# A change to a kernel

A Trainium2 kernel in Tile. Each change is traced through the code before it is run; then its result is given, and at the end why.

## The inputs

From the reference program:

~~~python
D_MODEL = 2048
BATCH = 1
SEQ = 256
DEPTH = 1
DEC_BATCH = 8
DEC_SEQ = 4
PAST_LEN = 2048
PAGE_SIZE = 128
CONV_DIM = D_MODEL // 2
CONV_GROUPS = 8
CONV_WIDTH = 3
SG_DIM = D_MODEL // 2
SG_GROUPS = 8
SG_HEAD = SG_DIM // SG_GROUPS
CHUNK = 128
D_FF = -(-8 * D_MODEL // (3 * 256)) * 256
N_MOD = 6
EPS = 1e-6
IN_SPLITS = (CONV_DIM, CONV_DIM, CONV_DIM, SG_DIM, SG_DIM, D_MODEL, D_MODEL)
IN_COLS = sum(IN_SPLITS)
kernel_name = "hybrid_shortconv_gmlp_decoder_step"
_drawn_inputs = setup_inputs
def setup_inputs(seed: int = 0) -> dict:
    key = jax.random.key(seed)
    ks = jax.random.split(key, 24)
    nrm = lambda k, shape, scale: jax.random.normal(k, shape, jnp.float32) * scale
    L = DEPTH
    return {
        "x_prompt": nrm(ks[0], (BATCH, SEQ, D_MODEL), 1.0),
        "x_sample": nrm(ks[1], (DEC_BATCH, DEC_SEQ, D_MODEL), 1.0),
        "state_conv": nrm(ks[2], (L, DEC_BATCH, CONV_WIDTH - 1, CONV_DIM), 1.0),
        "c_prompt": nrm(ks[3], (BATCH, D_MODEL), 1.0),
        "c_sample": nrm(ks[4], (DEC_BATCH, D_MODEL), 1.0),
        "g_mix": 1.0 + nrm(ks[5], (L, D_MODEL), 0.02),
        "g_ffn": 1.0 + nrm(ks[6], (L, D_MODEL), 0.02),
        "w_ada": nrm(ks[7], (L, D_MODEL, N_MOD * D_MODEL), 0.5 * D_MODEL ** -0.5),
        "b_ada": nrm(ks[8], (L, N_MOD * D_MODEL), 0.02),
        "w_in": nrm(ks[9], (L, D_MODEL, IN_COLS), D_MODEL ** -0.5),
        "w_conv": nrm(ks[10], (L, CONV_WIDTH, CONV_DIM), CONV_WIDTH ** -0.5),
        "g_v": 1.0 + nrm(ks[11], (L, SG_DIM), 0.02),
        "w_sg": nrm(ks[12], (L, SG_GROUPS, CHUNK, CHUNK), CHUNK ** -0.5),
        "b_sg": 1.0 + nrm(ks[13], (L, SG_GROUPS, CHUNK), 0.02),
        "w_pa": nrm(ks[14], (L, CONV_DIM, D_MODEL), CONV_DIM ** -0.5),
        "w_pb": nrm(ks[15], (L, SG_DIM, D_MODEL), SG_DIM ** -0.5),
        "w_out": nrm(ks[16], (L, D_MODEL, D_MODEL), D_MODEL ** -0.5),
        "w_ffn_in": nrm(ks[17], (L, D_MODEL, 2 * D_FF), D_MODEL ** -0.5),
        "w_ffn_out": nrm(ks[18], (L, D_FF, D_MODEL), D_FF ** -0.5),
        "g_final": 1.0 + nrm(ks[19], (D_MODEL,), 0.02),
    }
def setup_inputs(seed=0):
    import zlib
    import numpy as np
    out = dict(_drawn_inputs(seed))
    spreads = {}
    factors = {'g_ffn': 8.0, 'g_v': 7.889, 'b_sg': 24.519, 'g_final': 8.369}
    for name, (base, spread) in spreads.items():
        noise = np.random.default_rng([zlib.crc32(name.encode()), seed]).standard_normal(out[name].shape)
        drawn = base * np.exp(spread * noise) if base else spread * noise
        out[name] = __import__('jax').numpy.asarray(drawn.astype(out[name].dtype))
    for name, factor in factors.items():
        out[name] = (out[name] * factor).astype(out[name].dtype)
    return out
~~~

## The kernel

This version passes the check below. Parts that the changes do not touch are left out, as marked.

~~~python
import numpy as np
import concourse.bass as bass
# ... lines 3 to 8 stand in the diff
D = 2048
T = 288
TP = 256
TU = T + 10
NB = 8
NS = 4
NC = 9
DFF = 5632
SLOTS = 92
RAW = 5
SEG = 4
SPB = 4
# ... lines 21 to 27 stand in the diff
ADA_UNITS = [
    ("aA", (16, 16, 0, 0), 1, 4),
    ("aB", (17, 17, 1, 1), 2, 4),
    ("aC", (19, 21, 3, 5), 2, 2),
    ("aD", (23, 23, 7, 7), 1, 8),
    ("aE", (24, 28, 8, 12), 4, 1),
    ("a2", (32, 36, 40, 44), 4, 1),
    ("a3", (48, 52, 56, 60), 4, 1),
# ... lines 36 to 41 stand in the diff
    "wC": (3, 5, 3),
    "wD": (8, 8, 2),
    "pa": (0, 8, 2),
    "pb": (0, 8, 2),
    "wo": (0, 16, 1),
    "fk": (0, 4, 4),
# ... lines 48 to 53 left out
def decoder_kernel(tc, d):
    nc = tc.nc
    from contextlib import ExitStack
    with ExitStack() as es:
        def pool(name, bufs=1, **kw):
            return es.enter_context(tc.tile_pool(name=name, bufs=bufs, **kw))
        pc = pool("const")
        pw = pool("wstream")
# ... lines 62 to 68 stand in the diff
        ids[0] += 1
        return f"{s}_{ids[0]}"
    def const(name, shape, dt=F32):
        return pc.tile(shape, dt, tag=name, name=name)
    def slot(dt=F32, shape=(P, T)):
        return pslot.tile(list(shape), dt, tag="s", name=nm("s"), padded_shape=[P, TU])
    def tmp(n=T):
        return ptmp.tile([P, n], F32, tag="t", name=nm("t"), padded_shape=[P, TU])
    def psmain():
        return pps.tile([P, 512], F32, tag="main", name=nm("pm"), bufs=4)
    def psmisc():
        return pps.tile([P, 512], F32, tag="misc", name=nm("px"), bufs=3)
    V, A, G, PE, SY = nc.vector, nc.scalar, nc.gpsimd, nc.tensor, nc.sync
    ct = const("ct", [P, 16, NC])
    SY.dma_start(ct, d["c"])
    cp1 = const("cp1", [P, C1_END])
    SY.dma_start(cp1, d["cpack1"])
    cp = const("cp", [P, C2_END])
    bada = cp1[:, C_BADA : C_BADA + 96]
    gmix = cp1[:, C_GMIX : C_GMIX + 16]
    gffn = cp[:, C_GFFN : C_GFFN + 16]
    gfin = cp[:, C_GFIN : C_GFIN + 16]
    wconv = cp[:, C_WCONV : C_WCONV + 24].rearrange("p (m k) -> p m k", k=3)
    state = cp[:, C_STATE : C_STATE + 128].rearrange("p (m b k) -> p m b k", m=8, k=2)
    ident = cp[:, C_ID : C_ID + 128]
    mask = cp[:, C_MASK : C_MASK + 128]
# ... lines 95 to 100 stand in the diff
            SY.dma_start(x[:, a:b, :], d["x"][:, a:b, :])
        SY.dma_start(cp, d["cpack2"])
    ones = const("ones", [P, P])
    V.memset(ones, 1.0)
    mhalf = const("mhalf", [P, 16])
    V.memset(mhalf, -0.5)
    cs = const("cs", [P, 16, 32])
    V.memset(cs, 0.0)
    ctt = const("ctt", [P, 16, NC])
# ... lines 110 to 115 stand in the diff
    zout = const("zout", [P, 8, 18])
    class SquareSum:
        def __init__(self):
            self.acc, self.last = None, None
        def add(self, a):
            q = tmp() if self.last is not None else ptmp.tile([P, T], F32, tag="acc", name=nm("acc"), bufs=1)
            A.activation(q, a, AF.Square)
            if self.last is not None:
                if self.acc is None:
                    self.acc = self.last
# ... lines 126 to 145 stand in the diff
        for w, a, b in cols:
            V.scalar_tensor_tensor(r[:w, a:b], ps[:w, 3 + a : 3 + b], 1.0 / n, e[:w, a:b], ALU.mult, ALU.add)
        for w, a, b in cols:
# ... lines 149 to 160 stand in the diff
                start=True,
# ... lines 162 to 167 stand in the diff
        return ap.unsqueeze(2).to_broadcast([P, NB, NS])
    def split(a, n=T):
        hi = slot(F32R, (P, n))
        A.copy(hi, a)
        lo = slot(F32R, (P, n))
        V.tensor_tensor(lo, a, hi.bitcast(F32), ALU.subtract)
        return hi, lo
    def normed(kt, rb):
        t = slot()
        V.tensor_tensor(t, x[:, kt, :], rb, ALU.mult)
        return t
    def modulate(ks, get, gm, sh0, out):
        hs, his = {}, {}
        def affine(k, t):
            h = tmp()
            A.activation(
                h[:, :TP], t[:, :TP], AF.Identity, bias=mod[:, sh0 + k, 0:1], scale=gm[:, k, 0:1]
            )
            G.tensor_tensor(sam(h[:, TP:]), sam(t[:, TP:]), bc4(gm[:, k, 1:]), ALU.mult)
            G.tensor_tensor(sam(h[:, TP:]), sam(h[:, TP:]), bc4(mod[:, sh0 + k, 1:]), ALU.add)
            hi = slot(F32R)
            A.copy(hi, h)
            hs[k], his[k] = h, hi
        def finish_(k):
            lo = slot(F32R)
            V.tensor_tensor(lo, hs[k], his[k].bitcast(F32), ALU.subtract)
            out[k] = (his[k], lo)
        ts = {}
        n = len(ks)
        for i in range(n + 2):
            if i < n:
                ts[i] = get(ks[i])
            if 1 <= i <= n:
                affine(ks[i - 1], ts.pop(i - 1))
            if i >= 2:
                finish_(ks[i - 2])
    def residual(m, ps, gt0):
        t = tmp()
        V.tensor_tensor(sam(t[:, TP:]), sam(ps[:, TP:T]), bc4(mod[:, gt0 + m, 1:]), ALU.mult)
        V.scalar_tensor_tensor(x[:, m, :TP], ps[:, :TP], mod[:, gt0 + m, 0:1], x[:, m, :TP], ALU.mult, ALU.add)
        V.tensor_tensor(x[:, m, TP:], t[:, TP:], x[:, m, TP:], ALU.add)
    def gelu2(a):
        q = tmp()
        A.activation(q, a, AF.Square)
        V.tensor_scalar(q, q, GC, 1.0, ALU.mult, ALU.add)
        V.tensor_tensor(q, q, a, ALU.mult)
        A.activation(q, q, AF.Tanh, scale=GK)
        V.scalar_tensor_tensor(a, q, 1.0, a, ALU.add, ALU.mult)
    class Step:
        defer = False
        raw = None
        parts = None
    class Ada(Step):
# ... lines 221 to 226 stand in the diff
            n = self.nk * 512 * self.nq // self.ks
# ... lines 228 to 272 stand in the diff
            self.k0, self.nk, self.nm = STREAMS[name]
        def load(self):
            n = self.nk * self.nm * 128
            self.raw = pw.tile([P, n], F32, tag="raw", name=nm("raw"), bufs=RAW, padded_shape=[P, 2048])
            SY.dma_start(self.raw, d[self.name][self.idx])
        def split(self, most=99):
            n = self.nk * self.nm
            nseg = -(-n // SEG)
            per = -(-n // nseg)
            self.parts = self.parts or []
            for s in range(len(self.parts), n, per):
                if most == 0:
                    return
                most -= 1
                e = min(n, s + per)
                w = (e - s) * 128
                hi = pw.tile([P, w], F32R, tag="hi", name=nm("hi"), bufs=SPB, padded_shape=[P, SEG * 128])
                A.copy(hi, self.raw[:, s * 128 : e * 128])
                lo = pw.tile([P, w], F32R, tag="lo", name=nm("lo"), bufs=SPB, padded_shape=[P, SEG * 128])
                V.tensor_tensor(lo, self.raw[:, s * 128 : e * 128], hi.bitcast(F32), ALU.subtract)
                for i in range(e - s):
                    self.parts.append((hi[:, i * 128 : i * 128 + 128], lo[:, i * 128 : i * 128 + 128]))
        def run(self):
# ... lines 296 to 308 stand in the diff
                S["kps"] = [psmain() if j else psmisc() for j in range(self.nm)]
            nb = 16 // self.nk
            for k in range(self.nk):
                ah, al = self.rhs(self.idx * self.nk + k)
# ... lines 313 to 328 stand in the diff
        def run(self):
            self.f()
    units = {u[0]: u for u in ADA_UNITS}
    def ada(name):
        u = units[name]
        return [Ada(u, b) for b in range(16 // u[3])]
    S = {}
    def squares1():
        ss = SquareSum()
        for k in range(16):
# ... lines 339 to 351 stand in the diff
    def norm1b():
        for k in range(1, 16):
            xn[k] = slot()
            G.tensor_tensor(xn[k], x[:, k, :], S["rb1"], ALU.mult)
    xn = {}
    h1 = {}
    def mk_h1(k0, k1):
        def f():
            V.scalar_tensor_tensor(
                gm1[:, k0:k1, :],
                mod[:, 16 + k0 : 16 + k1, :],
                1.0,
                gmix[:, k0:k1].unsqueeze(2).to_broadcast([P, k1 - k0, NC]),
                ALU.add,
                ALU.mult,
            )
            modulate(range(k0, k1), xn.pop, gm1, 0, h1)
        return Do(f)
    part = {}
    def sinkA(m, ps):
        part[m] = slot()
        if m % 2:
            A.copy(part[m], ps[:, :T])
        else:
            V.tensor_copy(part[m], ps[:, :T])
    def sinkB(m, ps):
        V.tensor_tensor(part[m], ps[:, :T], part[m], ALU.add)
    ya, yb, u2 = {}, {}, {}
    vn, wsg = {}, {}
    def sinkD(m, ps):
        a = part[m]
        V.tensor_tensor(a, ps[:, :T], a, ALU.add)
        if 32 <= m < 40:
            gelu2(a)
            if m == 32:
                S["accv"] = SquareSum()
            S["accv"].add(a)
# ... lines 389 to 391 left out
        elif m >= 40:
            A.activation(a, a, AF.Tanh, scale=0.5)
        elif m >= 16:
            mix_conv(m - 16)
    def mix_conv(j):
        b, c, hc = part.pop(j), part.pop(8 + j), part.pop(16 + j)
        z = tmp()
        V.tensor_tensor(z, c, hc, ALU.mult)
        V.tensor_copy(zout[:, j, 0:2], z[:, TP - 2 : TP])
        V.tensor_copy(zout[:, j, 2:].rearrange("p (b k) -> p b k", k=2), sam(z[:, TP:])[:, :, 2:])
        zs = ptmp.tile([P, NB, 6], F32, tag="zs", name=nm("zs"), bufs=2)
# ... lines 403 to 407 left out
        V.scalar_tensor_tensor(o[:, 1:TP], z[:, : TP - 1], w[1], o[:, 1:TP], ALU.mult, ALU.add)
        V.scalar_tensor_tensor(o[:, 2:TP], z[:, : TP - 2], w[0], o[:, 2:TP], ALU.mult, ALU.add)
        os = sam(o[:, TP:])
        V.tensor_scalar(os, zs[:, :, 2:], w[2], None, ALU.mult)
        V.scalar_tensor_tensor(os, zs[:, :, 1:5], w[1], os, ALU.mult, ALU.add)
        V.scalar_tensor_tensor(os, zs[:, :, 0:4], w[0], os, ALU.mult, ALU.add)
# ... lines 414 to 431 stand in the diff
                    a = part[32 + 2 * i + q]
                    PE.transpose(ps[:w, 128 * q : 128 * q + 128], a[:, 128 * tb : 128 * tb + w], ident)
                t = slot(shape=(P, 256))
                V.scalar_tensor_tensor(
                    t[:w], ps[:w, :256], rv[:w, tb : tb + 1], S["gv"][i][:w], ALU.mult, ALU.mult
# ... lines 437 to 447 stand in the diff
            SY.dma_start(t, d["wsg"][:, 256 * i : 256 * i + 256])
            tv = t.rearrange("p (g t) -> p g t", g=2)
            G.tensor_tensor(tv, tv, mask.unsqueeze(1).to_broadcast([P, 2, P]), ALU.mult)
            b = slot(shape=(P, 256))
            SY.dma_start(b, d["bsg"][:, 256 * i : 256 * i + 256])
            wsg[i] = (tv, b.rearrange("p (g t) -> p g t", g=2))
        t = slot(shape=(32, 256))
        SY.dma_start(t, d["wsgs"])
        tv = t.rearrange("p (g t) -> p g t", g=8)
        G.tensor_tensor(tv, tv, masks[:32].unsqueeze(1).to_broadcast([32, 8, 32]), ALU.mult)
        wsg["s"] = tv
    def spatial(g):
        def f():
            i, q = g // 2, g % 2
            sl = slice(128 * q, 128 * q + 128)
            w, b = wsg[i]
            ps = psmisc()
            PE.matmul(ps[:, 0:128], vn[0, i][:, sl], w[:, q, :], start=True, stop=True)
            PE.matmul(ps[:, 128:256], vn[1, i][:, sl], w[:, q, :], start=True, stop=True)
            PE.matmul(ps[:, 256:288], vn[2, i][:32, sl], wsg["s"][:, g, :], start=True, stop=True)
            t = tmp()
            V.tensor_tensor(
                t[:, :TP].rearrange("p (n t) -> p n t", n=2),
                ps[:, :TP].rearrange("p (n t) -> p n t", n=2),
                b[:, q, :].unsqueeze(1).to_broadcast([P, 2, P]),
                ALU.add,
            )
            V.tensor_tensor(
                sam(t[:, TP:]), sam(ps[:, TP:T]), b[:, q, :NS].unsqueeze(1).to_broadcast([P, NB, NS]), ALU.add
            )
            V.scalar_tensor_tensor(t, t, 0.5, u2[g], ALU.mult, ALU.mult)
            yb[g] = split(t)
            part.pop(24 + g)
            if q:
                wsg.pop(i)
                for tb in range(3):
                    vn.pop((tb, i))
        return Do(f)
    m1, mg = {}, {}
    def sink_pa(m, ps):
        a = part.pop(40 + m)
        V.scalar_tensor_tensor(a, a, 1.0, ps[:, :T], ALU.add, ALU.mult)
        m1[m] = a
    def sink_pb(m, ps):
        b = part.pop(56 + m)
        V.scalar_tensor_tensor(b, b, 1.0, ps[:, :T], ALU.add, ALU.mult)
        a = m1.pop(m)
        V.tensor_tensor(a, a, b, ALU.add)
        mg[m] = split(a)
    def half_gt():
        V.tensor_scalar(mod[:, 32:48, :], mod[:, 32:48, :], 0.5, None, ALU.mult)
    def sink_wo(m, ps):
        residual(m, ps, 32)
        if m == 0:
            S["acc2"] = SquareSum()
        S["acc2"].add(x[:, m, :])
        if m == 8:
            V.scalar_tensor_tensor(
                gm2, mod[:, 64:80, :], 1.0, gffn.unsqueeze(2).to_broadcast([P, 16, NC]), ALU.add, ALU.mult
            )
        for k in range(2 * m - 16, 2 * m - 14) if m >= 8 else ():
            a = tmp(TU)
            A.activation(a[:, :TP], x[:, k, :TP], AF.Copy, scale=gm2[:, k, 0:1])
            G.tensor_tensor(sam(a[:, TP:T]), sam(x[:, k, TP:]), bc4(gm2[:, k, 1:]), ALU.mult)
            G.tensor_copy(a[:, T : T + NC], mod[:, 48 + k, :])
            G.memset(a[:, T + NC :], 0.0)
# ... lines 514 to 523 stand in the diff
        def f():
            modulate(range(k0, k1), lambda k: normed(k, S["rb2"]), gm2, 48, h2)
        return Do(f)
    act = {}
    def sink_fi(i, ps):
        f, up = i // 2, i % 2
        if not up:
            S["gate"] = ps
            return
        pg = S.pop("gate")
        t = tmp()
        A.activation(t, pg[:, :T], AF.Tanh, scale=0.5)
        V.scalar_tensor_tensor(t, t, 1.0, pg[:, :T], ALU.add, ALU.mult)
        V.scalar_tensor_tensor(t, t, 0.5, ps[:, :T], ALU.mult, ALU.mult)
        act[f] = split(t)
    def sink_fk(i, ps):
        w = ptmp.tile([P, NC], F32, tag="w9", name=nm("w9"), bufs=2)
        A.copy(w, ps[:, T : T + NC])
        t = slot()
        V.tensor_tensor(t, ps[:, :T], S["rb2"], ALU.mult)
        V.tensor_scalar(t[:, :TP], t[:, :TP], w[:, 0:1], None, ALU.add)
        V.tensor_tensor(sam(t[:, TP:]), sam(t[:, TP:]), bc4(w[:, 1:]), ALU.add)
        sink_fi(i, t)
    def sink_fo(q):
        def f(m, ps):
            residual(m, ps, 80)
            if q == 3:
                if m == 0:
                    S["acc3"] = SquareSum()
                S["acc3"].add(x[:, m, :])
                A.activation(x[:, m, :], x[:, m, :], AF.Copy, scale=gfin[:, m : m + 1])
        return f
    def finish():
        rb = rstd_bcast(token_rstd(S["acc3"], D))
        cuts = (0, 1, 2, 4, 6, 8, 10, 12, 14, 16)
        for i, j in zip(cuts, cuts[1:]):
            v = x[:, i:j, :]
            V.tensor_tensor(v, v, rb.unsqueeze(1).to_broadcast([P, j - i, T]), ALU.mult)
            SY.dma_start(d["o_y"][:, i:j, :], v)
    def weave(main, side, a, b, m=1):
        out, n = [], len(side)
        done = 0
        for i, s in enumerate(main):
            out.append(s)
            want = n if i >= b else max(0, (i - a + 1) * n // (b - a + 1))
            want -= (want % m) if i < b else 0
            out += side[done:want]
            done = max(done, want)
        return out
    rh1 = h1.__getitem__
    aA = ada("aA")
    steps = [Do(squares1)] + aA[:2] + [Do(rstd1)] + aA[2:] + [Do(norm1)]
    aA[3].defer = True
    steps += [Do(lambda: wA[0].split(1)), mk_h1(0, 1), Do(lambda: wA[0].split()), Do(norm1b)]
    wA = [Blk("wA", i, rh1, sinkA) for i in range(6)]
    wA[0].defer = True
    wB = [Blk("wB", i, rh1, sinkB) for i in range(9)]
# ... lines 581 to 595 stand in the diff
    steps += weave(steps2 + wo, side, 2, len(steps2) + 6, 2)
    steps.append(Do(rstd2))
    def ffin(q):
        fi = [Blk("fi", i - 4, h2.__getitem__, lambda j, ps: sink_fi(j + 4, ps)) for i in range(max(4, 22 * q), 22 * q + 22)]
        return fi
    def ffout(q):
# ... lines 602 to 613 stand in the diff
    pos = {id(s): i for i, s in enumerate(stream)}
    load_x()
    for s in stream[:AHEAD]:
        s.load()
    blks = [s for s in stream if isinstance(s, Blk)]
# ... lines 619 to 625 stand in the diff
            stream[i + AHEAD].load()
        while (
            nxt < len(blks)
            and blks[nxt].raw is not None
            and nxt <= cur + 1
            and not (blks[nxt].defer and blks[nxt] is not s)
        ):
            blks[nxt].split()
            nxt += 1
# ... lines 635 to 640 stand in the diff
    return np.ascontiguousarray(b.transpose(2, 1, 3, 0, 4)).reshape(c // (nmt * P), P, nmt * nk * P)
def _feat(v):
    return np.ascontiguousarray(v.reshape(-1, P).T)
def kernel(**inputs):
    import concourse.bacc as _bacc
    import concourse.tile as _tile
    from concourse.bass_utils import run_bass_kernel_spmd as _run
    a = {k: np.asarray(v) for k, v in inputs.items()}
    arr = {}
    xall = np.concatenate([a["x_prompt"][0], a["x_sample"].reshape(NB * NS, D)], 0)
    arr["x"] = np.ascontiguousarray(xall.reshape(T, 16, P).transpose(2, 1, 0))
    call = np.concatenate([a["c_prompt"], a["c_sample"]], 0)
    arr["c"] = np.ascontiguousarray(call.reshape(NC, 16, P).transpose(2, 1, 0))
    wsg = a["w_sg"][0]
    tt = np.arange(P)
    mask = (tt[:, None] <= tt[None, :]).astype(np.float32)
# ... lines 657 to 669 stand in the diff
                _feat(a["g_ffn"][0]),
                _feat(a["g_final"]),
                a["w_conv"][0].reshape(3, 8, P).transpose(2, 1, 0).reshape(P, 24),
                a["state_conv"][0].reshape(NB, 2, 8, P).transpose(3, 2, 0, 1).reshape(P, 128),
                np.eye(P, dtype=np.float32),
                mask,
# ... lines 676 to 680 left out
    arr["gv"] = np.ascontiguousarray(np.broadcast_to(a["g_v"][0][None], (P, 1024)))
    arr["bsg"] = np.ascontiguousarray(np.broadcast_to(a["b_sg"][0].reshape(1, 1024), (P, 1024)))
    arr["wsg"] = np.ascontiguousarray(wsg.transpose(2, 0, 1)).reshape(P, 1024)
    ws4 = wsg[:, :NS, :NS].transpose(2, 0, 1)
    arr["wsgs"] = np.ascontiguousarray(np.tile(ws4, (NB, 1, NB))).reshape(32, 256)
    wada = a["w_ada"][0]
    for name, fb, nq, nk in ADA_UNITS:
        w = nq * P
        cols = [wada[:, f * P : f * P + w].reshape(16, P, w) for f in fb]
        if fb[0] == fb[1]:
            s = np.stack([c[j % 2 :: 2] for j, c in enumerate(cols)], 2)
            nk //= 2
        else:
            s = np.stack(cols, 2)
        nb = s.shape[0] // nk
        s = s.reshape(nb, nk, P, 4 * w).transpose(0, 2, 1, 3)
        arr[name] = np.ascontiguousarray(s).reshape(nb, P, nk * 4 * w)
    src = {
        "wA": a["w_in"][0],
        "wB": a["w_in"][0],
        "wC": a["w_in"][0],
        "wD": a["w_in"][0],
        "pa": a["w_pa"][0],
# ... lines 704 to 706 left out
    wfi = a["w_ffn_in"][0].reshape(D, 2, DFF // P, P)
    src["fi"] = np.ascontiguousarray(wfi.transpose(0, 2, 1, 3)).reshape(D, 2 * DFF)
    for q in range(4):
        src[f"f{q}"] = a["w_ffn_out"][0]
    fk = src["fi"][:, : 4 * P].reshape(4, 4, P, 4 * P).transpose(0, 2, 1, 3)
    arr["fk"] = np.ascontiguousarray(fk).reshape(4, P, 16 * P)
    src["fi"] = src["fi"][:, 4 * P :]
    for name, (k0, nk, nmt) in STREAMS.items():
# ... lines 715 to 721 stand in the diff
    for k, s in outs.items():
        d[k] = nc.dram_tensor(k, s, F32, kind="ExternalOutput").ap()
    with _tile.TileContext(nc) as tc:
        decoder_kernel(tc, d)
    res = _run(nc, [{f"in_{k}": v for k, v in arr.items()}], core_ids=[0]).results[0]
    y = res["o_y"].reshape(P, 16, T).transpose(2, 1, 0).reshape(T, D)
    z = res["o_z"].reshape(P, 8, 18).transpose(2, 1, 0).reshape(18, 1024)
    return (
        np.ascontiguousarray(y[:TP]).reshape(1, TP, D),
        np.ascontiguousarray(y[TP:]).reshape(NB, NS, D),
        np.ascontiguousarray(z[:2]).reshape(1, 1, 2, 1024),
        np.ascontiguousarray(z[2:]).reshape(1, NB, 2, 1024),
        np.ascontiguousarray(res["o_vp"]).reshape(1, 1, P, 8, P),
        np.ascontiguousarray(res["o_vs"]).reshape(1, NB, NS, 8, P),
    )
~~~

## The check

Each version is built for the chip and then run in the instruction-level simulator with its race detector on. The run must end, and the outputs must be finite and agree with the reference within bounds. A version can fail by a data race, a semaphore race, a deadlock, NaN or inf, wrong values, a read of memory that it has not written, or a refusal by the build. The simulator fills memory that was never written with NaN and refuses most reads of bytes that still belong to an earlier tile. Tile gives a tile its slot at its first write; tiles of one tag take their slots in the order in which the code first writes them, while other ready work may be reordered; a deadlock over slots is found when the kernel is built.

## Change 1, to the kernel above

~~~diff
--- before.py
+++ after.py
@@ -3,6 +3,7 @@
 from concourse import mybir
 F32 = mybir.dt.float32
 F32R = mybir.dt.float32r
+BF16 = mybir.dt.bfloat16
 ALU = mybir.AluOpType
 AF = mybir.ActivationFunctionType
 P = 128
@@ -21,7 +22,7 @@
 GK = 0.7978845608028654
 GC = 0.044715
 EPS = 1e-6
-C_BADA, C_GMIX, C_SEL, C_SELK, C1_END = np.cumsum([0, 96, 16, 36, 18]).tolist()
+C_BADA, C_GMIX, C_SEL, C_SELK, C_SEL3, C1_END = np.cumsum([0, 96, 16, 36, 18, 36]).tolist()
 C_GFFN, C_GFIN, C_WCONV, C_STATE, C_ID, C_MASK, C_MASKS, C2_END = np.cumsum(
     [0, 16, 16, 24, 128, 128, 128, 32]
 ).tolist()
@@ -36,6 +37,8 @@
     ("a4", (64, 68, 72, 76), 4, 1),
     ("a5", (80, 84, 88, 92), 4, 1),
 ]
+FINE = ("a2", "a3", "a4", "a5")
+W1 = 3
 STREAMS = {
     "wA": (0, 1, 12),
     "wB": (1, 2, 8),
@@ -62,7 +65,8 @@
         pslot = pool("slots", SLOTS)
         ptmp = pool("tmp", 5)
         pps = pool("psum", 4, space=bass.MemoryType.PSUM)
-        _body(tc, nc, d, pc, pw, pslot, ptmp, pps)
+        with tc.manual_schedule(engines={nc.tensor.engine}):
+            _body(tc, nc, d, pc, pw, pslot, ptmp, pps)
 def _body(tc, nc, d, pc, pw, pslot, ptmp, pps):
     ids = [0]
     def nm(s):
@@ -95,6 +99,7 @@
     masks = cp[:, C_MASKS : C_MASKS + 32]
     sel = cp1[:, C_SEL : C_SEL + 36]
     selk = cp1[:, C_SELK : C_SELK + 18]
+    sel3 = cp1[:, C_SEL3 : C_SEL3 + 36]
     x = const("x", [P, 16, T])
     def load_x():
         for a, b in ((0, 5), (5, 10), (10, 14), (14, 16)):
@@ -110,6 +115,16 @@
     A.activation(ctt, ct, AF.Tanh, scale=0.5)
     V.scalar_tensor_tensor(ctt, ctt, 1.0, ct, ALU.add, ALU.mult)
     V.tensor_scalar(cs[:, :, :NC], ctt, 0.5, None, ALU.mult)
+    cs3 = const("cs3", [P, 16, 32], BF16)
+    V.memset(cs3, 0.0)
+    def split_c():
+        rest = cs[:, :, :NC]
+        for g in range(3):
+            c = cs3[:, :, NC * g : NC * g + NC]
+            V.tensor_copy(c, rest)
+            if g < 2:
+                V.tensor_tensor(ctt, rest, c, ALU.subtract)
+                rest = ctt
     mod = const("mod", [P, 96, NC])
     gm1 = const("gm1", [P, 16, NC])
     gm2 = const("gm2", [P, 16, NC])
@@ -126,20 +141,32 @@
                 else:
                     V.tensor_tensor(self.acc, self.acc, self.last, ALU.add)
             self.last = q
-    def token_rstd(ss, n, half=False):
-        r = ptmp.tile([P, 3], F32, tag="r", name=nm("r"), bufs=2)
+    def token_rstd(ss, n, half=False, gaps=None):
+        got = {}
+        steps = [lambda: sums(got, ss, 0), lambda: sums(got, ss, 3), lambda: roots(got, n, half)]
+        for f, gap in zip(steps, gaps or (0, 0, 0)):
+            if gaps:
+                later(f, gap)
+            else:
+                f()
+        return got
+    def sums(got, ss, c):
+        if c == 0:
+            got["ps"] = psmisc()
+        a = ss.last if c else ss.acc
+        for tb in range(3):
+            w = 128 if tb < 2 else 32
+            PE.matmul(
+                got["ps"][:w, c + tb : c + tb + 1],
+                a[:, 128 * tb : 128 * tb + w],
+                ones[:, 0:1],
+                start=True,
+                stop=True,
+            )
+    def roots(got, n, half):
+        ps = got["ps"]
+        r = got["r"] = ptmp.tile([P, 3], F32, tag="r", name=nm("r"), bufs=2)
         e = ptmp.tile([P, 3], F32, tag="e", name=nm("e"), bufs=2)
-        ps = psmisc()
-        for c, a in ((0, ss.acc), (3, ss.last)):
-            for tb in range(3):
-                w = 128 if tb < 2 else 32
-                PE.matmul(
-                    ps[:w, c + tb : c + tb + 1],
-                    a[:, 128 * tb : 128 * tb + w],
-                    ones[:, 0:1],
-                    start=True,
-                    stop=True,
-                )
         cols = ((P, 0, 2), (32, 2, 3))
         for w, a, b in cols:
             V.tensor_scalar(e[:w, a:b], ps[:w, a:b], 1.0 / n, EPS, ALU.mult, ALU.add)
@@ -149,12 +176,12 @@
             G.tensor_tensor(r[:w, a:b], r[:w, a:b], mhalf[:w, a:b], ALU.pow)
             if half:
                 V.tensor_scalar(r[:w, a:b], r[:w, a:b], 0.5, None, ALU.mult)
-        return r
-    def rstd_bcast(r):
+    def rstd_bcast(got):
+        r = got["r"]
         ps = psmisc()
         for tb in range(3):
             w = 128 if tb < 2 else 32
-            S["bc"] = PE.matmul(
+            PE.matmul(
                 ps[:, 128 * tb : 128 * tb + w],
                 r[:w, tb : tb + 1].to_broadcast([w, P]),
                 ident[:w, :w],
@@ -162,6 +189,38 @@
                 stop=True,
             )
         return ps[:, :T]
+    def again(of, moving, stop):
+        i = of.ins
+        PE.add_instruction(
+            mybir.InstMatmult(
+                name=nc.get_next_instruction_name(),
+                engine=i.engine,
+                ins=[PE.lower_ap(moving), i.ins[1]],
+                outs=i.outs,
+                start_tensor_calc=False,
+                stop_tensor_calc=stop,
+                tile_size=i.tile_size,
+                tile_position=i.tile_position,
+                bass_skip_group_check=True,
+                ldweights=False,
+            )
+        )
+    def triple(out, w, a, first, last):
+        (wh, wl), (ah, al) = w, a
+        PE.matmul(out, wh, ah, start=first, stop=False)
+        PE.matmul(out, wh, al, start=False, stop=False)
+        lh = PE.matmul(out, wl, ah, start=False, stop=last)
+        since[0] += 1
+        return lh
+    pending, since = [], [0]
+    def later(f, gap=0):
+        if not pending:
+            since[0] = 0
+        pending.append((f, gap))
+    def drain(force=False):
+        while pending and (force or since[0] >= pending[0][1]):
+            since[0] = 0
+            pending.pop(0)[0]()
     def sam(ap):
         return ap.rearrange("p (b s) -> p b s", s=NS)
     def bc4(ap):
@@ -221,6 +280,7 @@
         cur = {}
         def __init__(self, unit, blk):
             self.name, self.fb, self.nq, self.nk = unit
+            self.fine = self.name in FINE
             self.blk = blk
         def load(self):
             self.ks = 2 if self.fb[0] == self.fb[1] else 1
@@ -228,45 +288,65 @@
             self.raw = pw.tile([P, n], F32, tag="raw", name=nm("raw"), bufs=RAW, padded_shape=[P, 2048])
             SY.dma_start(self.raw, d[self.name][self.blk])
         def split(self):
-            pass
+            if self.fine and self.parts is None:
+                n = self.nk * 512 * self.nq
+                w1 = pw.tile([P, n], BF16, tag="w1", name=nm("w1"), bufs=W1, padded_shape=[P, 2048])
+                A.copy(w1, self.raw)
+                V.tensor_tensor(self.raw, self.raw, w1, ALU.subtract)
+                half = self.raw.bitcast(BF16)
+                w2, w3 = half[:, 1::2], half[:, 0::2]
+                V.tensor_tensor(w3, self.raw, w2, ALU.subtract)
+                self.parts = [w1, w2, w3]
         def run(self):
             w, ks = self.nq * 128, self.ks
             if self.blk == 0:
                 Ada.cur[self.name] = pps.tile([P, 512], F32, tag="ada", name=nm("ada"), bufs=1)
             acc = Ada.cur[self.name]
             for k in range(self.nk // ks):
-                for j in range(4):
-                    kt = self.blk * self.nk + k * ks + j % ks
-                    o = (k * 4 + j) * w
-                    self.last = PE.matmul(
-                        acc[32 * j : 32 * j + 32, :w],
-                        cs[:, kt, :],
-                        self.raw[:, o : o + w],
-                        start=(kt < ks),
-                        stop=(kt >= 16 - ks),
-                        tile_position=(0, 32 * j),
-                        skip_group_check=True,
-                    )
+                ms = []
+                for q in range(3 if self.fine else 1):
+                    for j in range(4):
+                        kt = self.blk * self.nk + k * ks + j % ks
+                        o = (k * 4 + j) * w
+                        last = kt >= 16 - ks and q == (2 if self.fine else 0)
+                        if q:
+                            again(ms[j], self.parts[q][:, o : o + w], last)
+                            continue
+                        m = PE.matmul(
+                            acc[32 * j : 32 * j + 32, :w],
+                            (cs3 if self.fine else cs)[:, kt, :],
+                            (self.parts[0] if self.fine else self.raw)[:, o : o + w],
+                            start=(kt < ks),
+                            stop=last,
+                            tile_position=(0, 32 * j),
+                            skip_group_check=True,
+                        )
+                        ms.append(m)
             if (self.blk + 1) * self.nk == 16 and not self.defer:
                 self.tail()
-        def tail(self):
+        def tail(self, gap=3):
             w, ks, acc = self.nq * 128, self.ks, Ada.cur[self.name]
             ev = ptmp.tile([P, 512], F32, tag="ev", name=nm("ev"), bufs=1)
             A.copy(ev[:, :w], acc[:, :w])
-            ps = psmisc()
-            sl, ng = (sel, 4) if ks == 1 else (selk, 2)
-            c = ng * NC
-            for q in range(self.nq):
-                PE.matmul(ps[:, c * q : c * q + c], ev[:, 128 * q : 128 * q + 128], sl, start=True, stop=True)
-            pv = ps[:, : c * self.nq].rearrange("p (q j i) -> p q j i", j=ng, i=NC)
-            for j in range(ng):
-                f, nq = self.fb[j * ks], self.nq
-                V.tensor_tensor(
-                    mod[:, f : f + nq, :],
-                    pv[:, :, j, :],
-                    bada[:, f : f + nq].unsqueeze(2).to_broadcast([P, nq, NC]),
-                    ALU.add,
-                )
+            def rest():
+                ps = psmisc()
+                sl, ng = (sel3 if self.fine else sel, 4) if ks == 1 else (selk, 2)
+                c = ng * NC
+                for q in range(self.nq):
+                    PE.matmul(ps[:, c * q : c * q + c], ev[:, 128 * q : 128 * q + 128], sl, start=True, stop=True)
+                pv = ps[:, : c * self.nq].rearrange("p (q j i) -> p q j i", j=ng, i=NC)
+                for j in range(ng):
+                    f, nq = self.fb[j * ks], self.nq
+                    V.tensor_tensor(
+                        mod[:, f : f + nq, :],
+                        pv[:, :, j, :],
+                        bada[:, f : f + nq].unsqueeze(2).to_broadcast([P, nq, NC]),
+                        ALU.add,
+                    )
+            if gap:
+                later(rest, gap)
+            else:
+                rest()
     class Blk(Step):
         def __init__(self, name, idx, rhs, sink):
             self.name, self.idx, self.rhs, self.sink = name, idx, rhs, sink
@@ -296,13 +376,11 @@
             for j in range(self.nm):
                 ps = psmain()
                 for k in range(self.nk):
-                    wh, wl = self.parts[j * self.nk + k]
-                    ah, al = self.rhs(self.k0 + k)
-                    first, last = k == 0, k == self.nk - 1
-                    PE.matmul(ps[:, :T], wh, ah, start=first, stop=False)
-                    PE.matmul(ps[:, :T], wh, al, start=False, stop=False)
-                    PE.matmul(ps[:, :T], wl, ah, start=False, stop=last)
+                    triple(ps[:, :T], self.parts[j * self.nk + k], self.rhs(self.k0 + k), k == 0, k == self.nk - 1)
+                    if k < self.nk - 1:
+                        drain()
                 self.sink(self.idx * self.nm + j, ps)
+                drain()
     class KBlk(Blk):
         def run(self):
             if self.idx == 0:
@@ -313,16 +391,16 @@
                 first, last = self.idx + k == 0, self.idx == nb - 1 and k == self.nk - 1
                 for j in range(self.nm):
                     ps = S["kps"][j]
-                    wh, wl = self.parts[k * self.nm + j]
-                    PE.matmul(ps[:, :TU], wh, ah, start=first, stop=False)
-                    PE.matmul(ps[:, :TU], wh, al, start=False, stop=False)
-                    self.last = PE.matmul(ps[:, :TU], wl, ah, start=False, stop=last)
+                    self.last = triple(ps[:, :TU], self.parts[k * self.nm + j], (ah, al), first, last)
+                    if not last:
+                        drain()
             if self.idx == nb - 1:
+                drain(True)
                 for j, ps in enumerate(S.pop("kps")):
                     self.sink(j, ps)
     class Do(Step):
-        def __init__(self, f):
-            self.f = f
+        def __init__(self, f, gap=0):
+            self.f, self.gap = f, gap
         def load(self):
             pass
         split = load
@@ -339,13 +417,10 @@
             ss.add(x[:, k, :])
         S["ss1"] = ss
     def rstd1():
-        with tc.issue_after(aA[1].last.ins):
-            S["r1"] = token_rstd(S["ss1"], D)
+        S["r1"] = token_rstd(S["ss1"], D)
     def norm1():
-        with tc.issue_after(aA[3].last.ins):
-            ps = rstd_bcast(S["r1"])
-        with tc.issue_after(S["bc"].ins):
-            aA[3].tail()
+        ps = rstd_bcast(S["r1"])
+        aA[3].tail(0)
         S["rb1"] = ptmp.tile([P, T], F32, tag="rb", name=nm("rb"), bufs=1)
         A.copy(S["rb1"], ps)
         xn[0] = normed(0, ps)
@@ -414,18 +489,18 @@
         V.tensor_tensor(o, o, b, ALU.mult)
         ya[j] = split(o)
         if j == 7:
-            G.dma_start(d["o_z"], zout)
+            SY.dma_start(d["o_z"], zout)
     def v_stats():
-        S["rv"] = token_rstd(S["accv"], 4096, True)
+        S["rv"] = token_rstd(S["accv"], 4096, True, (1, 1, 0))
         S["gv"] = []
         for i in range(4):
             t = slot(shape=(P, 256))
             SY.dma_start(t, d["gv"][:, 256 * i : 256 * i + 256])
             S["gv"].append(t)
     def v_transpose():
-        rv = S["rv"]
-        for i in range(4):
-            for tb in range(3):
+        def one(i, tb):
+            def f():
+                rv = S["rv"]["r"]
                 w = 128 if tb < 2 else 32
                 ps = psmisc()
                 for q in range(2):
@@ -437,11 +512,15 @@
                 )
                 vn[tb, i] = t
                 if tb == 1:
-                    G.dma_start(d["o_vp"][:, 256 * i : 256 * i + 256], t)
+                    SY.dma_start(d["o_vp"][:, 256 * i : 256 * i + 256], t)
                 if tb == 2:
-                    G.dma_start(d["o_vs"][:, 256 * i : 256 * i + 256], t[:32])
-        for k in range(32, 40):
-            part.pop(k)
+                    SY.dma_start(d["o_vs"][:, 256 * i : 256 * i + 256], t[:32])
+                    for q in range(2):
+                        part.pop(32 + 2 * i + q)
+            return f
+        for i in range(4):
+            for tb in range(3):
+                later(one(i, tb), 2)
     def sg_load():
         for i in range(4):
             t = slot(shape=(P, 256))
@@ -514,10 +593,9 @@
             xg[k] = split(a, TU)
     h2, xg = {}, {}
     def rstd2():
-        S["r2"] = token_rstd(S["acc2"], D)
+        S["r2"] = token_rstd(S["acc2"], D, gaps=(6, 3, 0))
     def norm2():
-        with tc.issue_after(fk[0].last.ins):
-            ps = rstd_bcast(S["r2"])
+        ps = rstd_bcast(S["r2"])
         S["rb2"] = ptmp.tile([P, T], F32, tag="rb", name=nm("rb"), bufs=1)
         A.copy(S["rb2"], ps)
     def mk_h2(k0, k1):
@@ -581,15 +659,16 @@
     wC = [Blk("wC", i, rh1, sinkB) for i in range(24)]
     steps += weave(wA, ada("aB") + [mk_h1(1, 3)], 1, 4)
     steps += weave(wB, ada("aC") + ada("aD") + [mk_h1(3, 8)], 0, 6)
-    steps += weave(wC, ada("aE") + [mk_h1(8, 16)], 0, 18)
+    steps += weave(wC, ada("aE") + [mk_h1(8, 16), Do(split_c)], 0, 18)
     def wD(m0, m1):
         return [Blk("wD", i, rh1, sinkD) for i in range(m0 // 2, m1 // 2)]
-    steps2 = wD(32, 40) + wD(24, 26) + [Do(v_stats)] + wD(26, 28) + [Do(v_transpose)] + wD(28, 32)
+    steps2 = wD(32, 40) + wD(24, 26) + [Do(v_stats)] + wD(26, 32)
     for j in range(0, 8, 2):
         steps2 += wD(j, j + 2) + wD(8 + j, 10 + j) + wD(16 + j, 18 + j)
-    steps2.append(Do(sg_load))
-    steps2 += weave(wD(40, 72), [spatial(g) for g in range(8)], 2, 12)
-    steps2 += [Blk("pa", i, ya.__getitem__, sink_pa) for i in range(8)]
+        if j == 0:
+            steps2.append(Do(v_transpose))
+    steps2 += wD(40, 72) + [Do(sg_load)]
+    steps2 += weave([Blk("pa", i, ya.__getitem__, sink_pa) for i in range(8)], [spatial(g) for g in range(8)], 1, 6)
     steps2 += [Blk("pb", i, yb.__getitem__, sink_pb) for i in range(8)]
     wo = [Blk("wo", i, mg.__getitem__, sink_wo) for i in range(16)]
     side = ada("a2") + [Do(half_gt)] + ada("a3") + ada("a4")
@@ -602,12 +681,12 @@
         return [Blk(f"f{q}", i, act.__getitem__, sink_fo(q)) for i in range(16)]
     fk = [KBlk("fk", i, xg.__getitem__, sink_fk) for i in range(4)]
     fk[0].defer = True
-    steps += [Do(fk[0].split), fk[0], Do(norm2), mk_h2(0, 6), fk[1], mk_h2(6, 11), fk[2], mk_h2(11, 16), fk[3]]
+    steps += [Do(fk[0].split, None), fk[0], Do(norm2, 6), mk_h2(0, 6), fk[1], mk_h2(6, 11), fk[2], mk_h2(11, 16), fk[3]]
     steps += weave(ffin(0), ada("a5"), 0, 17, 2)
     for q in range(3):
         nxt = ffin(q + 1)
         steps += nxt[:2] + ffout(q) + nxt[2:]
-    steps += ffout(3) + [Do(finish)]
+    steps += ffout(3) + [Do(finish, None)]
     AHEAD = RAW
     n = len(steps)
     stream = [s for s in steps if not isinstance(s, Do)]
@@ -619,7 +698,10 @@
     nxt, cur = 0, 0
     for s in steps:
         if isinstance(s, Do):
-            s.run()
+            if pending and s.gap is not None:
+                later(s.run, s.gap)
+            else:
+                s.run()
             continue
         i = pos[id(s)]
         if i + AHEAD < len(stream):
@@ -635,6 +717,9 @@
         s.run()
         if isinstance(s, Blk):
             cur += 1
+        for t in stream[i + 1 : i + 4]:
+            if isinstance(t, Ada):
+                t.split()
 def _pack(w, k0, nk, nmt):
     c = w.shape[1]
     b = w[k0 * P : (k0 + nk) * P].reshape(nk, P, c // (nmt * P), nmt, P)
@@ -657,13 +742,16 @@
     r = np.arange(32)
     masks = np.zeros((P, 32), np.float32)
     masks[:32] = (r[:, None] // NS == r[None, :] // NS) & (r[:, None] <= r[None, :])
+    sel3 = np.zeros((P, 36), np.float32)
     sel = np.zeros((P, 36), np.float32)
     selk = np.zeros((P, 18), np.float32)
     for j in range(4):
         for i in range(NC):
             sel[32 * j + i, NC * j + i] = 1
+            for g in range(3):
+                sel3[32 * j + NC * g + i, NC * j + i] = 1
             selk[32 * j + i, NC * (j // 2) + i] = 1
-    arr["cpack1"] = np.ascontiguousarray(np.concatenate([_feat(a["b_ada"][0]), _feat(a["g_mix"][0]), sel, selk], 1))
+    arr["cpack1"] = np.ascontiguousarray(np.concatenate([_feat(a["b_ada"][0]), _feat(a["g_mix"][0]), sel, selk, sel3], 1))
     arr["cpack2"] = np.ascontiguousarray(
         np.concatenate(
             [
@@ -715,7 +803,7 @@
         if name != "fk":
             arr[name] = _pack(src[name], k0, nk, nmt)
     outs = {"o_y": (P, 16, T), "o_z": (P, 8, 18), "o_vp": (P, 1024), "o_vs": (32, 1024)}
-    nc = _bacc.Bacc("TRN2", target_bir_lowering=False, num_devices=1)
+    nc = _bacc.Bacc("TRN2", target_bir_lowering=False, num_devices=1, dynamic_dma_scratch_size=2048)
     d = {}
     for k, v in arr.items():
         d[k] = nc.dram_tensor(f"in_{k}", v.shape, mybir.dt.from_np(v.dtype), kind="ExternalInput").ap()
~~~

### Trace

1. Hunks in order.
 - Constants: BF16, `C_SEL3`, `FINE`, `W1 = 3`. cpack1 widens from 166 to 202 columns.
 - `_body` runs under `tc.manual_schedule(engines={nc.tensor.engine})`.
 - New const `cs3` [P,16,32] bf16, filled by `split_c`.
 - `token_rstd` is cut into `sums`, `sums`, `roots`, optionally queued by `later`.
 - New helpers: `again`, `triple`, `later`, `drain`.
 - `Ada.split` writes tag "w1" and rewrites `raw`. `Ada.run` makes three passes for fine units. `tail` queues `rest`.
 - `issue_after` is removed. The output DMAs move from G to SY.
 - `v_transpose` is deferred and placed after j == 0. `sg_load` and the `spatial` steps move later.
 - `Do` gains a gap. Ada blocks are split up to three ahead.
 - `sel3` is packed on the host, and the DMA scratch is set to 2048.

2. Layout of `sel3`. The offsets are 0, 96, 112, 148, 166, 202, and the host concatenates `sel, selk, sel3` in that order. Its rows are `32*j + NC*g + i`, at most 96+18+8 = 122. Columns of `cs3` are 9g+i, so acc row 32j+9g+i holds part g of token i, and `sel3` sums the three parts. Rows 27..31 of each quadrant come from the memset zeros, so all 128 rows of `ev` are finite.

3. Is `cs3` written before use? `V.memset(cs3, 0.0)` fills everything. In `split_c`, g=0 rounds `cs`, g=1 rounds the remainder in `ctt`, and g=2 rounds what is left. The last use of `ctt` in the setup comes earlier. `Do(split_c)` closes the wC side list, after wC[17], possibly queued behind the `rest` of aE (gap 3). Each wC block makes 15 triples with drains, so wC[18] runs it. The first a2 matmul follows main step 2 of the next weave. Ordered.

4. `Ada.split`: n = 1*512*4 = 2048, so w1 is 4096 bytes. `V.tensor_tensor(self.raw, self.raw, w1, ALU.subtract)` leaves an exact remainder of at most about 16 significant bits. `half[:, 1::2]` is the upper half-word, a truncated bf16. `V.tensor_tensor(w3, self.raw, w2, ALU.subtract)` writes the lower half-word of the word it reads at the same index. Does this corrupt w2? The high bytes are not in the output. Element i touches only word i, and the fp32 input excludes the packed mode, while two tensor inputs exclude the two-port one. The remaining bits fit bf16, so w1+w2+w3 reproduces the weight. The moving operand is then a bf16 pattern of step 2, 512 columns, one bank. Legal.

5. `Ada.run` for a2: nk=1, ks=1, k=0, kt=blk. For q=0 four matmuls load `cs3[:, kt, :]` into column tiles 0, 32, 64, 96. For q=1 and q=2 `again` streams with `ldweights=False`. Are the weights still there? Each j owns its column tile, nothing is issued on TensorE between the passes in code, and the manual schedule keeps code order. All four tiles hold the same kt. The start flag is True only at kt=0, q=0; the Trainium skill's PSUM page puts the clear at bank × written quadrant, so the four groups do not clear one another. `stop` falls on q=2 of kt=15. How the builder treats the hand-made instruction is not on the printed lines; it carries lowered operands and the original outputs.

6. Are raw and w1 ready, and is there a slot cycle? At index i the loop loads i+5, and after the run it splits i+1..i+3, all loaded. At most three w1 tiles are live when the next is taken, because the run of block i is already in the code. The matmuls freeing the oldest precede the new write. No cycle.

7. Space: new w1 3*4096 = 12288, cs3 1024, cpack1 144 before padding, together 13456 bytes. The scratch falls from 16384, the SWDGE carveout the Trainium skill gives on its SBUF page, to 2048, returning 14336. The printed G DMAs have all become SY, so the small ring has no printed user. Fits.

8. Deferred aB `rest`. wA has nm=12; aB[3] and `mk_h1(1, 3)` follow wA[4]. `rest` waits for 3 triples, and wA[5] supplies 12; `mk_h1` with gap 0 runs in the same drain. wB then finds h1[1], h1[2]. For wB (16 triples each) aC's tail comes after wB[4], and aD's tail with `mk_h1(3, 8)` after wB[5]; both drain in the next block. The single `ev` is thus read before its next write.

9. a2, a3, a4 in the long weave: steps2 has 63 entries, side 49, b = 69. a3[15] follows main 49 (pa5), and its `rest` and the queued s5 drain in pa6. s6 and s7 run directly, so all yb exist before pb. a4[15] follows wo[6]; wo[7] has 16 triples, so `mod[:, 64:80]` is written before `sink_wo` reads it at m == 8. `half_gt` comes after a2's rest. All precede their readers.

10. Slot tag "s", 92 slots, with TensorE now fixed in order: can `v_transpose` lock? At wD there are 72 parts and h1[8..15] with 16, making 88; `gv` makes 92. In the j=0 group each mix_conv frees three parts, two of them already at the z product, and takes two for ya: 92, 91, 90. Lines around `o` are left out; even a slot for `o` fits after the two freed.
 - i=0, tb=0 and 1: 91, 92. For tb=2 a 93rd seems required, with psmisc limited to three, and the next mix_conv lies behind on TensorE.

11. That count needs correction. The last readers of parts 32 and 33 are the tb=2 transposes, which write PSUM and need no slot. After them 90 remain; vn[2,0] makes 91, and gv[0] is released at 90. Each i returns to 90, and the last trip i=3 does the same. The three misc banks suffice, so TensorE never waits on work behind itself.

12. Other slot stretches. `mk_h1(3, 8)` reaches 94 only if h1[1], h1[2] stay; they are released by wB[6..8], whose sinks take no slot. `mk_h1(8, 16)` likewise waits on wC only, and `sinkB` allocates nothing. At the end of wD(40,72): ya 16, vn 12, parts 40, h1 16 = 84. `sg_load` needs 9 more, and h1 is released as wD ends.

13. `token_rstd` with gaps. accv: `sums` at one triple each, `roots` at once after; `S["rv"]["r"]` is read only inside `one`, which stands later in the queue. acc2: gaps 6, 3, 0 are met inside the 16 triples of fk[0], so norm2 then finds `r`. Misc banks there: kps[0], the sums bank, the broadcast bank = 3, and the sums bank is freed by `roots`. The held `last` takes one of five tmp buffers.

14. norm1: `rstd_bcast`, then `aA[3].tail(0)`, runs at once; mod and rb1 precede `mk_h1(0, 1)`. `finish` uses gap None with an ungapped `token_rstd`. a5's rest drains during fi, long before `sink_fo`.

15. Weighing: no certain fault was found. The riskiest access is `again` reading w2 and w3 in place over `raw` with retained weights; it is closed by `self.parts = [w1, w2, w3]` being formed before the run and by the fixed TensorE order. The remaining doubt is builder treatment of the raw instruction and of `bitcast` to a narrower type, and a slot cycle through unseen lines. The forecast is a pass.

Verdict before the run: it passes the check (chance of passing: 77 in 100).

### Result

The version passed the check.

## Why change 1 passed

A near version deadlocked:

~~~text
DeadlockException: Deadlock detected!
Tile s_1121_5485 (needed by I-5486, InstDMACopy from kernel.py::503) is waiting for a slot of tag 's' of pool 'slots' (bufs=92); all of that tag's slots are held by s_1005_4867, s_1006_4869, s_1011_4912, s_1012_4914, s_1050_5127, s_1051_5129, s_1056_5172, s_1057_5174, s_1095_5387, s_1096_5389, s_1101_5432, s_1102_5434, s_1113_5465, s_1114_5468, s_1115_5470, s_1116_5473, s_1117_5475, s_1118_5478, s_1119_5480, s_1120_5483, s_131_475, s_133_481, s_135_487, s_137_493, s_139_499, s_141_505, s_143_511, s_145_517, s_171_595, s_173_601, s_175_607, s_177_613, s_179_619, s_181_625, s_183_631, s_185_637, [cut]
[cut]
~~~

From that version to this one (the hunks that bear on the fault; 18 others are left out):

~~~diff
--- before.py
+++ after.py
@@ -637,7 +668,6 @@
         if j == 0:
             steps2.append(Do(v_transpose))
-    steps2.append(Do(sg_load))
-    steps2 += weave(wD(40, 72), [spatial(g) for g in range(8)], 2, 12)
-    steps2 += [Blk("pa", i, ya.__getitem__, sink_pa) for i in range(8)]
+    steps2 += wD(40, 72) + [Do(sg_load)]
+    steps2 += weave([Blk("pa", i, ya.__getitem__, sink_pa) for i in range(8)], [spatial(g) for g in range(8)], 1, 6)
     steps2 += [Blk("pb", i, yb.__getitem__, sink_pb) for i in range(8)]
     wo = [Blk("wo", i, mg.__getitem__, sink_wo) for i in range(16)]
~~~

The place where the near version locked is tag "s" at `sg_load`. After the last `mix_conv` it holds 40 parts, 16 tiles of `ya`, 12 of `vn` and 16 of h1[8..15], 84 of `SLOTS = 92`. `sg_load` takes nine more: 84 + 9 = 93.

The near version ran `sg_load` before `wD(40,72)`. s_1113 to s_1120 are its first eight tiles. The waiting s_1121 is then the ninth, filled by `SY.dma_start(t, d["wsgs"])`; the message names the tile, and this pairing follows from the count. `spatial(0)` reads `wsg["s"]`, and its matmul stood among the wD blocks. Under `tc.manual_schedule` for TensorE, which the near version is taken to share since the printed hunk does not show it, the later wD blocks, last readers of h1, stayed behind it. So the tile waited for h1, h1 for wD, and wD for the tile.

`steps2 += wD(40, 72) + [Do(sg_load)]` breaks the cycle. Those blocks take no new slot, the release of h1 leaves 68 held, and nine more make 77. The spatial steps then weave into pa. The rule comes from the message and the order of the code.

The kernel before change 1 had the same early `sg_load`. Likely its protection was the absence of `manual_schedule`, which let ready wD matmuls pass the spatial ones (not run in isolation). A build deadlock gives no program.

On a chip. No chip run of this version is shown, and a pass in the simulator leaves that open.

The trace in hindsight. The forecast was right. Step 12 decided it: 84 held, nine needed, h1 released by wD first.

False:
- Step 3, "after wC[17]" and "wC[18] runs it": 18*18//19 = 17, so `split_c` follows wC[18].
- Step 3, a2 after "main step 2": the first pair is emitted after main index 4.
- Step 8, "after wB[4]" and "after wB[5]": 5*11//7 = 7, so aC's tail follows wB[5], and aD's tail with `mk_h1(3, 8)` follows wB[6].
- Step 12, "wB[6..8]": only wB[7] and wB[8] remain then.

None alters the order of writers and readers. Step 5 left the hand-made instruction's treatment open and step 10 rested on left-out lines around `o`; the pass settles both for the build and simulator only.

To carry over. When one engine's order is fixed, add up the slots held at each allocation that later work on that engine needs, and check that the tiles to be released have their last readers ahead of that work.
